# A change to a kernel

A Trainium2 kernel in raw Bass. Each change is traced through the code before it is run; then its result is given, and at the end why.

## The inputs

From the reference program:

~~~python
D_MODEL = 1024
BATCH = 1
SEQ = 256
DEPTH = 2
CHUNK = 64
EPS = 1e-6
F_MIN = 1e-6
DKA = 128
HA = D_MODEL // DKA
WA = HA * DKA
HB = 8
DKB = D_MODEL // HB
DVB = 2 * DKB
WB_QK = HB * DKB
WB_V = HB * DVB
ROPE_BASE = 10000.0
RET_GN_EPS = 1e-5
NC = 64
HC = D_MODEL // NC
WC = HC * NC
W_LORA = 64
A_LORA = 64
RWKV_GN_EPS = 64e-5
C_SHIFT = 3 * WC + 2 * W_LORA + 2 * A_LORA
IN_SIZES = (WA, WA, WA, WA, WA,
            WB_QK, WB_QK, WB_V, WB_V,
            C_SHIFT, WC,
            3 * D_MODEL)
IN_OFFSETS = tuple(int(v) for v in np.cumsum(IN_SIZES)[:-1])
N_IN = int(sum(IN_SIZES))
_first_inputs = first_inputs
_narrow_inputs = first_inputs
N_A_LAYERS = DEPTH // 2
N_B_LAYERS = DEPTH - N_A_LAYERS
D_FF = 2816
FFN_HALF = 0.5
MEM_TOKENS = 256
MEM_HEADS = 4
MEM_HEAD_DIM = 64
MEM_WIDTH = MEM_HEADS * MEM_HEAD_DIM
MIX_WIDTH = D_MODEL - MEM_WIDTH
CONV_CH = MIX_WIDTH
CONV_WIDTH = 3
MLA_HEADS = 6
QK_NOPE_DIM = 128
QK_ROPE_DIM = 64
V_HEAD_DIM = 128
Q_BLOCK = 128
def setup_inputs(seed=0):
    out = dict(first_inputs(seed))
    for name, value in second_inputs(seed + 1).items():
        if name != "x":
            out[name + "_2"] = value
    return out
def setup_inputs(seed=0):
    import zlib
    import numpy as np
    out = dict(_drawn_inputs(seed))
    spreads = {}
    factors = {'norm_g_2': 4.346,
     'mem_norm_g_2': 34.793,
     'g_mem_q_2': 42.979,
     'g_mem_k_2': 36.833,
     'g_q_lora_2': 36.054,
     'g_q_nope_2': 39.042,
     'g_q_rope_2': 63.225,
     'kv_norm_g_2': 36.483,
     'g_ckv_2': 45.263,
     'g_k_nope_2': 44.891,
     'g_k_rope_2': 57.421}
    for name, (base, spread) in spreads.items():
        noise = np.random.default_rng([zlib.crc32(name.encode()), seed]).standard_normal(out[name].shape)
        drawn = base * np.exp(spread * noise) if base else spread * noise
        out[name] = __import__('jax').numpy.asarray(drawn.astype(out[name].dtype))
    for name, factor in factors.items():
        out[name] = (out[name] * factor).astype(out[name].dtype)
    return out
~~~

## The kernel

This version passes the check below. Parts that the changes do not touch are left out, as marked.

~~~python
import math
from contextlib import ExitStack
import numpy as np
import concourse.bass as bass
from concourse import mybir
F32 = mybir.dt.float32
U32 = mybir.dt.uint32
I32 = mybir.dt.int32
ALU = mybir.AluOpType
ACT = mybir.ActivationFunctionType
AX = mybir.AxisListType
P = 128
D = 1024
T = 256
TT = T // P
KT = D // P
DEPTH = 2
HB = 8
DKA = 128
DVB = 256
# ... lines 21 to 24 left out
MIX = 768
MLA_H = 6
QR = 64
QLORA = 384
KVLORA = 256
MEM_H, MEM_D = 4, 64
EPS = 1e-6
# ... lines 32 to 57 left out
    cols, at = {}, 0
# ... lines 59 to 105 left out
    half = DKA // 2
# ... lines 107 to 126 left out
class Queue:
    def __init__(self, name, sem):
        self.name, self.sem, self.items = name, sem, []
        self.last = None
        self.before_next = []
        self.clock = 0.0
    def wait(self, *steps):
        self.before_next += [w for w in steps if w is not None]
    def do(self, fn, *after, chain=False):
# ... lines 136 to 138 left out
        if chain and self.last is not None:
            waits.append(self.last)
        step = Step(self)
        self.items.append((fn, waits, step))
        self.last = step
# ... lines 144 to 146 left out
    def dma(self, fn, sem_value, *after):
        def start(e):
            fn(e).then_inc(sem_value[0], 16)
        self.do(start, *after)
        return sem_value
    def count(self):
        for _, waits, _ in self.items:
# ... lines 154 to 158 left out
        for _, _, step in self.items:
# ... lines 160 to 177 left out
        self.base, self.size, self.at = base, size, base
class Stream:
    def __init__(self, part, tasks, before):
        self.part, self.tasks, self.before = part, list(tasks), before
# ... lines 182 to 186 left out
class Program:
    def __init__(self, nc, ctx, t):
        self.nc, self.ctx, self.t = nc, ctx, t
        def sb(name, n, dt=F32):
            return ctx.enter_context(nc.sbuf_tensor(name, [P, n], dt))
        def sem(name):
            return ctx.enter_context(nc.semaphore(name))
        self.sem = sem
        self.pe, self.dve, self.act, self.pool, self.sp = (
            Queue(n, sem(f"{n}_done")) for n in ("pe", "dve", "act", "pool", "sp"))
# ... lines 197 to 201 left out
        self.yT = sb("y_features", 2 * KT * T)
# ... lines 203 to 210 left out
        self.banks = [ctx.enter_context(nc.psum_tensor(f"bank{i}", [P, 512], F32)) for i in range(8)]
# ... lines 212 to 218 left out
    def ends(self):
        return [self.pe.last, self.dve.last, self.act.last, self.pool.last]
    def take(self, *shape):
        n = int(np.prod(shape))
        p = self.part
        assert p.at + n <= p.base + p.size, (p.at, n, p.base, p.size)
        a = self.arena_t[:, p.at:p.at + n]
        p.at += n
        return _view(a, shape)
    def bank(self):
        i = self.unused_banks.pop(0)
        return i, self.banks[i][:, :], self.bank_free[i]
    def release(self, i, *steps):
        self.bank_free[i] = list(steps)
        self.unused_banks.append(i)
    def const(self, name):
        o, n = CF[name]
        return self.cf[:, o:o + n]
# ... lines 237 to 239 left out
    def col(self, name, i=0):
        o = VC[name] + i
        return self.vec[:, o:o + 1]
    def load(self, dst, src, *after):
        s = self.sem(f"load{self.n_misc}")
        self.n_misc += 1
        return self.sp.dma(lambda e: e.dma_start(dst, src), (s, 16), *after)
    def weights(self, tensor, offset, kt, n):
        i = self.unused_slots.pop(0)
        self.slot_uses[i] += 1
        w = kt * n
        dst = self.ring[:, i * SLOT:i * SLOT + w]
        src = tensor[offset:offset + P * w].rearrange("(p f) -> p f", p=P)
        loaded = self.sp.dma(lambda e: e.dma_start(dst, src), (self.slot_sem[i], 16 * self.slot_uses[i]),
                             self.slot_reader[i])
        return i, dst.rearrange("p (k n) -> p k n", k=kt), loaded
# ... lines 256 to 258 left out
    def mm(self, out, lhsT, rhs, start, stop, *after):
        return self.pe.do(lambda e: e.matmul(out, lhsT, rhs, start=start, stop=stop, skip_group_check=True), *after)
    def transpose(self, out, in_, *after):
        eye = self.const("eye")
        return self.pe.do(lambda e: e.transpose(out, in_, eye), *after)
    def tt(self, q, out, a, b, op, *after):
        return q.do(lambda e: e.tensor_tensor(out, a, b, op), *after, chain=True)
    def ts(self, q, out, a, s1, op0, s2=None, op1=None, after=()):
        if op1 is None:
            return q.do(lambda e: e.tensor_scalar(out, a, s1, None, op0), *after, chain=True)
        return q.do(lambda e: e.tensor_scalar(out, a, s1, s2, op0, op1), *after, chain=True)
    def stt(self, out, a, s, b, op0, op1, *after):
        return self.dve.do(lambda e: e.scalar_tensor_tensor(out, a, s, b, op0, op1), *after, chain=True)
# ... lines 272 to 275 left out
    def activation(self, out, in_, func, *after, bias=None, scale=1.0, accum=None):
        kw = {}
        if bias is not None:
            kw["bias"] = bias
        if accum is not None:
            kw["accum_out"] = accum
        return self.act.do(lambda e: e.activation(out, in_, func, scale=scale, **kw), *after, chain=True)
# ... lines 283 to 285 left out
    def copy(self, q, out, in_, *after):
        if q is self.act:
            return q.do(lambda e: e.copy(out, in_), *after, chain=True)
        return q.do(lambda e: e.tensor_copy(out, in_), *after, chain=True)
    def memset(self, q, out, v, *after):
        return q.do(lambda e: e.memset(out, v), *after, chain=True)
    def rstd(self, out, in_, scale, eps, *after):
        s = self.ts(self.dve, out, in_, scale, ALU.mult, eps, ALU.add, after=after)
        r = self.activation(out, out, ACT.Sqrt, s)
        return self.dve.do(lambda e: e.reciprocal(out, out), r, chain=True)
def scratch_task(g, before):
    g.dve.wait(*before)
    g.act.wait(*before)
    g.pool.wait(*before)
def stage(g):
    g.part = Part(0, g.arena_size)
    g.scratch_free = g.ends()
    scratch_task(g, g.scratch_free)
def side_by_side(g, *streams):
    base, live = 0, []
    for size, tasks in streams:
        live.append(Stream(Part(base, size), tasks, g.ends()))
        base += size
    assert base <= g.arena_size, base
    while live:
        st = min(live, key=lambda st: max(g.pe.clock, st.ready_at))
        g.part = st.part
        if st.pieces is None:
            st.part.at = st.part.base
            st.pieces = st.tasks.pop(0)(st.before)
        try:
            st.ready_at = expected_start(next(st.pieces))
        except StopIteration as end:
            st.before, st.pieces, st.ready_at = end.value, None, 0.0
            if not st.tasks:
                live.remove(st)
def _view(a, shape):
    if len(shape) == 1:
        return a
# ... lines 325 to 356 stand in the diff
    for k0 in range(0, n_tiles, 2):
        b, bank, free = g.bank()
        ks = range(k0, min(k0 + 2, n_tiles))
        for j, k in enumerate(ks):
            for t in range(TT):
                tr = g.transpose(bank[:, j * T + t * P:j * T + (t + 1) * P], tile(k, t), free, ready)
        for j, k in enumerate(ks):
            done = g.ts(g.dve, out[:, k, :], bank[:, j * T:(j + 1) * T], g.col(gain, k), ALU.mult,
                        after=(tr, out_free))
        g.release(b, done)
    return done
def project_features(g, weight, x, x_ready, n_tiles, evacuate, kt=KT, c0=0, done=True):
    slot, w, loaded = weight
    for k0 in range(0, n_tiles, 2):
        b, bank, free = g.bank()
        m = min(2, n_tiles - k0)
        for j in range(m):
            for k in range(kt):
                c = c0 + (k0 + j) * P
                last = g.mm(bank[:, j * T:(j + 1) * T], w[:, k, c:c + P], x[:, k, :], k == 0, k == kt - 1,
                            free, loaded, x_ready)
                if k % 4 == 3 and (j, k) != (m - 1, kt - 1):
                    yield None
        if k0 + 2 >= n_tiles and done:
# ... lines 381 to 383 left out
def project_tokens(g, weight, x, x_ready, n, evacuate, kt=KT, c0=0, done=True):
    slot, w, loaded = weight
    for t in range(TT):
        b, bank, free = g.bank()
        for k in range(kt):
            last = g.mm(bank[:, 0:n], x[:, k, t * P:(t + 1) * P], w[:, k, c0:c0 + n], k == 0, k == kt - 1,
# ... lines 390 to 397 left out
    for _ in gen:
# ... lines 399 to 418 left out
class Layer:
    def __init__(self, g, l):
        self.g, self.l = g, l
        self.off, at = {}, 0
        for name, _, n in w_in_chunks():
            self.off[name] = (at, n)
            at += P * KT * n
    def w(self, name):
        at, n = self.off[name]
        return self.g.weights(self.g.t[f"w_in{self.l}"], at, KT, n)
def rwkv_codes(g, ly, h_ready):
    drain(shifted(g, ly, ly.w("codes"), 24, 2, g.codes, h_ready))
    return g.activation(g.codes[:, 0, :], g.codes[:, 0, :], ACT.Tanh, g.shift_done)
def shifted(g, ly, weight, tile0, n_tiles, out, h_ready, c0=0, done=True):
    l = ly.l
    def evacuate(b, bank, k0, last):
        m = bank.shape[1]
        for j in range(m):
            k = tile0 + k0 + j
            s = g.activation(out[:, k0 + j, :], bank[:, j, :], ACT.Copy, last, g.mu_ready,
                             scale=g.mu_rest[:, k:k + 1])
# ... lines 440 to 446 left out
    yield from project_features(g, weight, g.hT3, h_ready, n_tiles, evacuate, c0=c0, done=done)
def rwkv_quarter(g, ly, qt, h_ready, scratch_free):
    scratch_task(g, scratch_free)
    l, dve, pool, act = ly.l, g.dve, g.pool, g.act
    NT, NH = 2, 4
# ... lines 452 to 476 left out
    for t in range(TT):
        b, bank, free = g.bank()
        for n in range(NT):
            tr = g.transpose(bank[:, n * P:(n + 1) * P], v[:, n, t * P:(t + 1) * P], free, v_ready)
# ... lines 481 to 484 left out
    sq = g.tt(dve, ex, kk, kk, ALU.mult)
    yield sq
    for n0 in range(0, NT, 2):
        b, bank, free = g.bank()
        bank = bank.rearrange("p (j t) -> p j t", j=2)
# ... lines 490 to 494 left out
    for d in range(2):
        scores_read = pe_end
        for code, lora, loaded, bias, out in ((0, lora_w, lw, f"w0{d}{l}", sig), (1, lora_a, la, f"a0{d}{l}", a)):
# ... lines 498 to 549 left out
        for step, c in enumerate((0, 1) if d == 0 else (1, 0)):
# ... lines 551 to 553 left out
            xs = g.copy(dve, xT, g.const("eye").unsqueeze(1).to_broadcast([P, NH, P]))
            for h in range(NH):
                n, rows = h // 2, slice(64 * (h % 2), 64 * (h % 2) + 64)
                b, bank, free = g.bank()
                pair = kr[rows, n, c, :, :].rearrange("p s t -> p (s t)")
# ... lines 559 to 661 left out
    for n0 in range(0, NT, 2):
        b, bank, free = g.bank()
        bank = bank.rearrange("p (j t) -> p j t", j=2)
# ... lines 665 to 686 left out
    yT = g.y_of[branch]
    for n0 in range(0, n_tiles, 2):
        b, bank, free = g.bank()
# ... lines 690 to 703 left out
        g.y_ready[branch] = g.tt(dve, y, y, gate[:, n0:n0 + 2, :], ALU.mult)
        yield None
    return [tr, g.y_ready[branch]]
def hgrn_quarter(g, ly, qt, h_ready, scratch_free):
    scratch_task(g, scratch_free)
    l, dve, pool, act = ly.l, g.dve, g.pool, g.act
    NH = 2
# ... lines 711 to 714 left out
    at = g.take(TT, NH, P)
    cross = g.take(TT, NH, P)
    o = _view(bf.rearrange("p n t -> p (n t)"), (TT, NH * P))
    ss = g.take(TT * NH)
    totf, totb = g.take(NH * TT), g.take(NH * TT)
    done = {}
# ... lines 721 to 724 left out
    q_ready = done["q"]
    for d, (name, key, b_) in enumerate((("a_ff", kf, bf), ("a_fb", kb, bb))):
        def f_evacuate(b, bank, k0, last, d=d, key=key, b_=b_):
# ... lines 728 to 751 left out
        for src, dst, w in ((bf, k_, lf), (bb, tmp, lb)):
# ... lines 753 to 796 left out
    both = k_
    s = g.tt(dve, both, kf, kb, ALU.add)
    yield s
    b, bank, free = g.bank()
# ... lines 801 to 805 left out
    s_ = g.copy(act, at, bk, m)
    g.release(b, s_)
    diag = s_
    yield m
    for level in (P,) + LEVELS:
        ready = yield from scaled(level, m)
        yield ready
        b, bank, free = g.bank()
# ... lines 814 to 828 left out
        b, bank, free = g.bank()
# ... lines 830 to 836 left out
    sq = q_.rearrange("p n t -> p (n t)").rearrange("p (h v) -> p h v", v=P)
# ... lines 838 to 845 left out
def retention_quarter(g, ly, qt, h_ready, scratch_free):
    scratch_task(g, scratch_free)
    l, dve, pool, act = ly.l, g.dve, g.pool, g.act
    NH = 2
# ... lines 850 to 855 left out
    sq = _view(g.arena_t[:, g.part.base:g.part.base + 2 * NH * T], (TT * NH, DVB))
# ... lines 857 to 859 left out
        b, bank, free = g.bank()
        bank = bank.rearrange("p (j t) -> p j t", j=2)
# ... lines 862 to 868 left out
        def qk_evacuate(b, bank, k0, last, dst=dst):
# ... lines 870 to 872 left out
    for s_ in range(2):
        rotated = rotate((q, k)[s_], copied[s_])
        def v_evacuate(b, bank, t, last, s_=s_):
# ... lines 876 to 879 left out
    for s_ in range(2):
        def g_evacuate(b, bank, k0, last, s_=s_):
# ... lines 882 to 886 left out
        b, bank, free = g.bank()
        bank = bank.rearrange("p (j t) -> p j t", j=2)
# ... lines 889 to 893 left out
        b, bank, free = g.bank()
        bank = bank.rearrange("p (t v) -> p t v", t=TT)
# ... lines 896 to 903 left out
    dve.wait(os_)
# ... lines 905 to 908 left out
def branch_out(g, ly, branch, br, wname, kts, h_ready, scratch_free):
# ... lines 910 to 913 left out
    n_chunks = kts // KT
    m, s, gt = None, None, []
    for s_ in range(4):
        def m_evacuate(b, bank, k0, last, s=s):
            gt.append(g.activation(gates, bank, ACT.Sigmoid, last, s))
            g.release(b, gt[-1])
        yield from project_features(g, ly.w(f"m{br}{s_}"), g.hT3, h_ready, 2, m_evacuate)
        b, bank, free = g.bank()
        for c in range(n_chunks):
            slot, w, loaded = g.weights(g.t[wname], (s_ * n_chunks + c) * P * KT * 256, KT, 256)
            for j in range(2):
                for k in range(KT):
                    m = g.mm(bank[:, j * T:(j + 1) * T], w[:, k, j * P:(j + 1) * P],
                             g.y_of[branch][:, c * KT + k, :], k == 0 and c == 0 and j == 0,
                             k == KT - 1 and c == n_chunks - 1, free, loaded, g.y_ready[branch])
                    if k % 4 == 3 and (j, k) != (1, KT - 1):
# ... lines 930 to 934 left out
        mixed = g.mixT3[:, 2 * s_:2 * s_ + 2, :]
        if s_ not in g.mix_started:
            g.mix_started.add(s_)
# ... lines 938 to 940 left out
            g.tt(dve, mixed, mixed, part, ALU.add)
        g.release(b, s)
        yield None
    g.y_read[branch] = m
# ... lines 945 to 977 stand in the diff
        g.codes_ready = rwkv_codes(g, ly, h_ready)
        g.mix_started = set()
        rwkv = [lambda before, i=i: rwkv_quarter(g, ly, i, h_ready, before) for i in range(4)]
        rwkv.append(lambda before: branch_out(g, ly, "c", 2, f"w_c{l}", KT, h_ready, before))
        hgrn = [lambda before, i=i: hgrn_quarter(g, ly, i, h_ready, before) for i in range(4)]
        hgrn.append(lambda before: branch_out(g, ly, "a", 0, f"w_a{l}", KT, h_ready, before))
        ret = [lambda before, i=i: retention_quarter(g, ly, i, h_ready, before) for i in range(4)]
        ret.append(lambda before: branch_out(g, ly, "b", 1, f"w_b{l}", 2 * KT, h_ready, before))
        side_by_side(g, (RWKV_PART, rwkv), (HGRN_PART, hgrn), (RET_PART, ret))
        ready = into_residual(g, f"w_out{l}", g.mixT3, KT, 1.0, g.dve.last)
        g.mix_read = g.pe.last
    return ready
def final_norm(g, ready):
    stage(g)
# ... lines 992 to 1002 stand in the diff
        while out:
            yield out.pop(0)
    while out:
# ... lines 1006 to 1012 stand in the diff
    for c in range(FT):
        def evacuate(b, bank, k0, last, c=c):
            s = g.activation(silu[c % 2], bank[:, 0, :], ACT.Silu, last, used[c % 2])
            used[c % 2] = g.tt(g.dve, act_t[:, c, :], silu[c % 2], bank[:, 1, :], ALU.mult, s)
            g.release(b, used[c % 2])
        drain(project_features(g, g.weights(g.t[name + "w13"], c * P * KT * 256, KT, 256), g.hT3, h_ready, 2,
                               evacuate))
    return into_residual(g, name + "w2", act_t, FT, 0.5, g.dve.last)
def head_norm_features(g, src, n_tiles, ones, width, gain, out, sq, rs, ready, gain_step=0):
    dve = g.dve
    s = g.tt(dve, sq, src, src, ALU.mult, ready)
    for n0 in range(0, n_tiles, 2):
        b, bank, free = g.bank()
        m_ = min(2, n_tiles - n0)
        bk = bank.rearrange("p (j t) -> p j t", j=2)[:, 0:m_, :]
        for j in range(m_):
            m = g.mm(bk[:, j, :], g.const(ones), sq[:, n0 + j, :], True, True, free, s)
        g.release(b, g.rstd(rs[:, n0:n0 + m_, :], bk, 1.0 / width, EPS, m))
    return g.stt(out, src, g.col(gain), rs, ALU.mult, ALU.mult)
def softmax_rows(g, bank, n, p, stat, scale, m, bias=None):
    mx, sm = stat[:, 0:1], stat[:, 1:2]
    g.reduce(mx, bank, ALU.max, m)
    s = g.ts(g.dve, mx, mx, -scale, ALU.mult)
# ... lines 1036 to 1081 stand in the diff
    raw, sq, rs = g.take(2, T), g.take(2, T), g.take(2, T)
    for t in range(TT):
        s = g.activation(hn[:, t, :], mem[:, t, :], ACT.Square, ml, accum=ss[:, t:t + 1])
# ... lines 1085 to 1113 stand in the diff
                gc_ready = s
# ... lines 1115 to 1136 stand in the diff
    pi_ = g.take(TT)
    ang, n, r = g.take(TT, 32), g.take(TT, 32), g.take(TT, 32)
    pos = g.small[:, 128:130]
    pl = g.load(g.pos_i[:, :], g.t["positions"], g.scratch_free)
    g.copy(dve, pos, g.pos_i[:, :], pl)
    for t in range(TT):
        g.ts(dve, ang[:, t, :], g.const("inv_freq"), pos[:, t:t + 1], ALU.mult)
# ... lines 1144 to 1148 left out
    for out, turns, shift in ((g.sin_t, 0.0, 0.0), (g.cos_t, 0.25, math.pi / 2)):
        g.ts(dve, n, ang, 1.0 / (2 * math.pi), ALU.mult, turns, ALU.add)
        g.ts(dve, n, n, magic, ALU.add)
        g.ts(dve, n, n, magic, ALU.subtract)
        g.stt(r, n, -c1, ang, ALU.mult, ALU.add)
        g.stt(r, n, -c2, r, ALU.mult, ALU.add)
        g.stt(r, n, -c3, r, ALU.mult, ALU.add)
        if shift:
            g.ts(dve, r, r, shift, ALU.add)
        s = g.ts(dve, r, r, lim, ALU.min, -lim, ALU.max)
        a = g.activation(out, r, ACT.Sin, s)
        dve.wait(a)
    return a
def token_norm(g, src, groups, width, ss, sq, gain, out, ready):
    g.tt(g.dve, sq, src, src, ALU.mult, ready)
    g.reduce(ss, sq, ALU.add)
    g.rstd(ss, ss, 1.0 / width, EPS)
    shape = list(src.shape)
    s = g.tt(g.dve, out, src, ss.unsqueeze(2).to_broadcast(shape), ALU.mult)
    if gain is not None:
        s = g.tt(g.dve, out, out, gain.unsqueeze(1).to_broadcast(shape), ALU.mult)
    return s
def rope(g, z, heads, t, out, tmp, rope_ready):
    dve = g.dve
    cos = g.cos_t[:, t, :].unsqueeze(1).to_broadcast([P, heads, 32])
    sin = g.sin_t[:, t, :].unsqueeze(1).to_broadcast([P, heads, 32])
# ... lines 1175 to 1177 left out
    g.tt(dve, tmp, z2, sin, ALU.mult)
    g.tt(dve, o1, o1, tmp, ALU.subtract)
    g.tt(dve, o2, z2, cos, ALU.mult)
    g.tt(dve, tmp, z1, sin, ALU.mult)
    return g.tt(dve, o2, o2, tmp, ALU.add)
# ... lines 1183 to 1189 stand in the diff
    ss = g.take(8)
    kr, krr, tmp = g.take(TT, 64), g.take(TT, P), g.take(32)
    g_rope = g.take(64)
    ckvT = g.take(2, T)
    raw, sqk, rs = g.take(MLA_H, T), g.take(MLA_H, T), g.take(MLA_H, T)
    gl = g.load(g_rope, g.t["gk_rope"].partition_broadcast(P), g.scratch_free, g.dve.last, g.act.last)
    for c0, n_ in ((0, 256), (256, 64)):
        wt = g.weights(g.t["w_dkv"], c0 * P * KT, KT, n_)
        for b, bank, t, last in banks_of(project_tokens, g, wt, g.hT3, h_ready, n_):
            s = g.copy(g.act, c[:, t, c0:c0 + n_], bank, last)
            g.release(b, s)
    n = token_norm(g, c[:, :, 0:256], TT, 256, ss[:, 0:2], sq[:, :, 0:256], None, c[:, :, 0:256], s)
    token_norm(g, c[:, :, 256:320], TT, 64, ss[:, 2:4], sq[:, :, 256:320], g_rope, kr, gl)
# ... lines 1203 to 1206 left out
    b, bank, free = g.bank()
    for t in range(TT):
        tr = g.transpose(bank[:, t * P:(t + 1) * P], krr[:, t, :], free, r)
    krd = g.copy(g.act, krT, bank[:, 0:T], tr)
    g.release(b, krd)
    for b, bank, k0, last in banks_of(project_features, g, g.weights(g.t["w_ukv"], 0, 2, MIX), ckvT, ck, MLA_H, kt=2):
        s = g.copy(g.act, raw[:, k0:k0 + 2, :], bank, last)
        g.release(b, s)
    kn = head_norm_features(g, raw, MLA_H, "ones", 128, "kn_g", knT, sqk, rs, s)
    slot, w, loaded = g.weights(g.t["w_ukv"], P * 2 * MIX, 2, MIX)
    for c0, n_ in ((0, 512), (512, 256)):
        for b, bank, t, last in banks_of(project_tokens, g, (slot, w, loaded), ckvT, ck, n_, kt=2, c0=c0, done=n_ == 256):
# ... lines 1219 to 1268 stand in the diff
        for j in range(m_):
# ... lines 1270 to 1309 stand in the diff
    mem_v = g.mixT3[:, 2:4, :]
    krT = g.mixT3[:, 4, :]
    knT = g.yT3[:, KT:KT + 6, :]
    g.arena_size -= TT * MIX
    v = _view(g.arena_t[:, g.arena_size:g.arena_size + TT * MIX], (TT, MIX))
    for l in range(DEPTH):
# ... lines 1316 to 1328 stand in the diff
def build(nc, t, out, stop=None, dbg=None):
    with ExitStack() as ctx:
        g = Program(nc, ctx, t)
        g.codes_t = ctx.enter_context(nc.sbuf_tensor("codes", [P, 2 * T], F32))
        g.mu_t = ctx.enter_context(nc.sbuf_tensor("mu_rest", [P, 26], F32))
# ... lines 1334 to 1339 left out
        g.x3, g.hT3 = _view(g.x[:, :], (TT, D)), _view(g.hT[:, :], (KT, T))
        g.ya3 = _view(g.ya[:, :], (KT, T))
        g.yc3 = _view(g.yc[:, :], (KT, T))
        g.mixT3, g.yT3 = _view(g.mixT[:, :], (KT, T)), _view(g.yT[:, :], (2 * KT, T))
        g.x_loaded = g.load(g.x3, t["x"].rearrange("(t p) d -> p t d", p=P))
        g.vec_loaded = g.load(g.vec[:, :], t["vectors"])
        cf = g.load(g.cf[:, :], t["const_f"])
        cm = g.load(g.cm[:, :], t["const_m"])
        for q in (g.pe, g.dve, g.act, g.pool):
            q.wait(g.vec_loaded, cf, cm)
        g.scratch_free = []
        ready = block_one(g, 1 if stop == "layer0" else DEPTH)
        if stop is None:
            ready = final_norm(g, ready)
            ready = block_two(g, ready)
# ... lines 1355 to 1361 stand in the diff
            q.number()
        block = ctx.enter_context(nc.Block())
        @block.sync
        def _(e):
            g.sp.emit(e)
            e.wait_ge(stored, 16)
        @block.tensor
        def _(e):
            g.pe.emit(e)
        @block.vector
        def _(e):
            g.dve.emit(e)
        @block.scalar
        def _(e):
            g.act.emit(e)
        @block.gpsimd
        def _(e):
# ... lines 1379 to 1383 left out
def layout(inputs):
# ... lines 1385 to 1387 left out
    f["mem"] = a["mem_2"][0]
    f["positions"] = np.ascontiguousarray(a["positions_2"][0].reshape(TT, P).T)
    f["final_g"] = a["final_norm_g"]
    f["gk_rope"], f["gq_rope"] = a["g_k_rope_2"], a["g_q_rope_2"][0]
# ... lines 1392 to 1435 left out
    f["conv_in"] = np.concatenate([_tiles(w, 0, D, c, c + 256) for c in range(0, 2560, 256)])
    w = a["mla_w_in_2"][0]
    f["mla_in"] = np.concatenate([_tiles(w, 0, D, c, d) for c, d in ((0, 256), (256, QLORA), (QLORA, QLORA + 256))])
# ... lines 1439 to 1459 left out
~~~

## The check

Each version is built for the chip and then run in the instruction-level simulator with its race detector on. The run must end, and the outputs must be finite and agree with the reference within bounds. A version can fail by a data race, a semaphore race, a deadlock, NaN or inf, wrong values, a read of memory that it has not written, or a refusal by the build. The simulator fills memory that was never written with NaN and refuses most reads of bytes that still belong to an earlier tile.

## Change 1, to the kernel above

~~~diff
--- before.py
+++ after.py
@@ -325,32 +325,31 @@
     names = "abcdef"[:len(shape)]
     return a.rearrange(f"p ({' '.join(names)}) -> p {' '.join(names)}",
                        **{n: s for n, s in zip(names, shape)})
-def norm_features(g, src, gain, out, out_read, after=()):
+def norm_features(g, src, gain, out, out_read, ready):
     sq = g.take(TT, D)
     ss = g.take(TT)
     diag = g.take(TT, P)
+    one = g.take(1)
+    g.activation(one, g.const("ones")[:, 0:1], ACT.Sqrt)
+    banks = [g.bank() for _ in range(KT // 2)]
     for t in range(TT):
-        a = g.activation(sq[:, t, :], src[:, t, :], ACT.Square, *after, accum=ss[:, t:t + 1])
-    g.rstd(ss, ss, 1.0 / D, EPS, a)
-    for t in range(TT):
+        a = g.activation(sq[:, t, :], src[:, t, :], ACT.Square, ready[t], accum=ss[:, t:t + 1])
+        r = g.rstd(ss[:, t:t + 1], ss[:, t:t + 1], 1.0 / D, EPS, a)
         r = g.ts(g.dve, diag[:, t, :], g.const("eye"), ss[:, t:t + 1], ALU.mult)
-    done = [None, None]
-    for k0 in range(0, KT, 2):
-        b, bank, free = g.bank()
-        for j in range(2):
-            for t in range(TT):
-                m = g.mm(bank[:, j * T + t * P:j * T + (t + 1) * P], src[:, t, (k0 + j) * P:(k0 + j + 1) * P],
-                         diag[:, t, :], True, True, free, r)
-        i = (k0 // 2) % 2
-        for j in range(2):
-            if i == 0:
-                done[i] = g.ts(g.dve, out[:, k0 + j, :], bank[:, j * T:(j + 1) * T], g.col(gain, k0 + j), ALU.mult,
-                               after=(m, out_read))
-            else:
-                done[i] = g.activation(out[:, k0 + j, :], bank[:, j * T:(j + 1) * T], ACT.Copy, m, out_read,
-                                       scale=g.col(gain, k0 + j))
-        g.release(b, done[i])
-    return done
+        for k in range(KT):
+            b, bank, free = banks[k // 2]
+            o = (k % 2) * T + t * P
+            m = g.mm(bank[:, o:o + P], src[:, t, k * P:(k + 1) * P], diag[:, t, :], True, True, free, r)
+            if t < TT - 1 or k % 2 == 0:
+                continue
+            for j in (k - 1, k):
+                half = bank[:, (j % 2) * T:(j % 2) * T + T]
+                if (k // 2) % 2 == 0:
+                    s = even = g.ts(g.dve, out[:, j, :], half, g.col(gain, j), ALU.mult, after=(m, out_read))
+                else:
+                    s = odd = g.activation(out[:, j, :], half, ACT.Copy, m, out_read, scale=g.col(gain, j))
+            g.release(b, s)
+    return [even, odd]
 def transpose_features(g, tile, n_tiles, gain, out, ready):
     done = None
     out_free = g.pe.last
@@ -945,33 +944,35 @@
     return [m, dve.last]
 def into_residual(g, wname, src, k_tiles, scale, ready):
     held = [g.bank() for _ in range(4)]
+    ends = [None] * 4
     for k0 in range(0, k_tiles, 2):
         slot, w, loaded = g.weights(g.t[wname], k0 * P * D, 2, D)
         for t in range(TT):
             for s_ in range(2):
                 b, bank, free = held[2 * t + s_]
                 for k in range(2):
-                    m = g.mm(bank, src[:, k0 + k, t * P:(t + 1) * P], w[:, k, s_ * 512:(s_ + 1) * 512],
-                             k0 + k == 0, k0 + k == k_tiles - 1, free, loaded, ready)
+                    ends[2 * t + s_] = g.mm(bank, src[:, k0 + k, t * P:(t + 1) * P], w[:, k, s_ * 512:(s_ + 1) * 512],
+                                            k0 + k == 0, k0 + k == k_tiles - 1, free, loaded, ready)
         g.slot_done(slot)
+    done = [None] * TT
     for i, (b, bank, _) in enumerate(held):
         xs = g.x3[:, i // 2, (i % 2) * 512:(i % 2) * 512 + 512]
         if scale == 1.0:
-            s = g.tt(g.dve, xs, bank, xs, ALU.add, m)
+            done[i // 2] = g.tt(g.dve, xs, bank, xs, ALU.add, ends[i])
         else:
-            s = g.stt(xs, bank, scale, xs, ALU.mult, ALU.add, m)
-        g.release(b, s)
-    return s
+            done[i // 2] = g.stt(xs, bank, scale, xs, ALU.mult, ALU.add, ends[i])
+        g.release(b, done[i // 2])
+    return done
 def block_one(g, n_layers=DEPTH):
     lower_bounds(g)
-    ready = g.x_loaded
+    ready = [g.x_loaded] * TT
     g.y_of = {"c": g.yc3, "a": g.ya3, "b": g.yT3}
     g.y_read, g.y_ready = {"a": None, "b": None, "c": None}, {}
     g.mix_read = None
     for l in range(n_layers):
         ly = Layer(g, l)
         stage(g)
-        h_ready = norm_features(g, g.x3, f"norm_g{l}", g.hT3, g.pe.last, after=(ready,))
+        h_ready = norm_features(g, g.x3, f"norm_g{l}", g.hT3, g.pe.last, ready)
         a, b_ = VC[f"mu0{l}"], VC[f"mu1{l}"]
         g.tt(g.dve, g.mu_rest, g.vec[:, a:a + 26], g.vec[:, b_:b_ + 26], ALU.add)
         g.mu_ready = g.ts(g.dve, g.mu_rest, g.mu_rest, -1.0, ALU.mult, 1.0, ALU.add)
@@ -992,11 +993,9 @@
     gain, sq, ss = g.take(D), g.take(TT, D), g.take(TT)
     gl = g.load(gain, g.t["final_g"].partition_broadcast(P), g.scratch_free)
     for t in range(TT):
-        s = g.activation(sq[:, t, :], g.x3[:, t, :], ACT.Square, ready, accum=ss[:, t:t + 1])
+        s = g.activation(sq[:, t, :], g.x3[:, t, :], ACT.Square, ready[t], accum=ss[:, t:t + 1])
     g.rstd(ss, ss, 1.0 / D, EPS, s)
-    for t in range(TT):
-        r = g.stt(g.x3[:, t, :], g.x3[:, t, :], ss[:, t:t + 1], gain, ALU.mult, ALU.mult, gl)
-    return r
+    return [g.stt(g.x3[:, t, :], g.x3[:, t, :], ss[:, t:t + 1], gain, ALU.mult, ALU.mult, gl) for t in range(TT)]
 def banks_of(stage, *args, **kw):
     out = []
     for _ in stage(*args, lambda *bank: out.append(bank), **kw):
@@ -1006,7 +1005,7 @@
         yield out.pop(0)
 def ffn(g, name, gain, ready):
     stage(g)
-    h_ready = norm_features(g, g.x3, gain, g.hT3, g.pe.last, after=(ready,))
+    h_ready = norm_features(g, g.x3, gain, g.hT3, g.pe.last, ready)
     act_t = g.take(FT, T)
     silu = [g.take(T) for _ in range(2)]
     used = [None, None]
@@ -1036,46 +1035,47 @@
     e = g.activation(p, bank, ACT.Exp, s, bias=mx, scale=scale, accum=sm)
     g.dve.do(lambda q: q.reciprocal(sm, sm), e, chain=True)
     return e, g.ts(g.dve, p, p, sm, ALU.mult)
-def memory_attention(g, l, q_raw, q_ready, out, mem_kT, mem_v, kv_ready):
-    sq, rs, q = g.take(2, T), g.take(2, T), g.take(2, T)
+def memory_queries(g, l, weight, q, h_ready):
+    raw, sq, rs = g.take(2, T), g.take(2, T), g.take(2, T)
+    for b, bank, k0, last in banks_of(project_features, g, weight, g.hT3, h_ready, 2):
+        s = g.copy(g.act, raw, bank, last)
+        g.release(b, s)
+        yield s
+    return head_norm_features(g, raw, 2, "block_ones", MEM_D, f"mq_g{l}", q, sq, rs, s)
+def memory_heads(g, pair, q, q_ready, out, mem_kT, mem_v, kv_ready, out_free):
     ps = [g.take(T) for _ in range(2)]
     stat = [g.take(2) for _ in range(2)]
     pT = [g.take(2, T) for _ in range(2)]
-    qn = head_norm_features(g, q_raw, 2, "block_ones", MEM_D, f"mq_g{l}", q, sq, rs, q_ready)
-    out_free = g.pe.last
-    turn, pe_used, tr_used = 0, [None, None], [None, None]
-    ob, obank, ofree = None, None, None
-    for h in range(MEM_H):
-        rows = slice(64 * (h % 2), 64 * (h % 2) + 64)
+    tr_used = [None, None]
+    ob, obank, ofree = g.bank()
+    for h in (0, 1):
+        rows = slice(64 * h, 64 * h + 64)
         for t in range(TT):
-            i = turn % 2
-            turn += 1
             b, bank, free = g.bank()
-            m = g.mm(bank[:, 0:T], q[rows, h // 2, t * P:(t + 1) * P], mem_kT[rows, h // 2, :], True, True,
-                     free, qn, kv_ready)
-            g.act.wait(tr_used[i])
-            e, pr = softmax_rows(g, bank[:, 0:T], T, ps[i], stat[i], MEM_D ** -0.5, m)
+            m = g.mm(bank[:, 0:T], q[rows, pair, t * P:(t + 1) * P], mem_kT[rows, pair, :], True, True,
+                     free, q_ready, kv_ready)
+            g.act.wait(tr_used[t])
+            e, pr = softmax_rows(g, bank[:, 0:T], T, ps[t], stat[t], MEM_D ** -0.5, m)
             g.release(b, e)
+            yield pr
             b, bank, free = g.bank()
             for j in range(2):
-                tr = g.transpose(bank[:, j * P:(j + 1) * P], ps[i][:, j * P:(j + 1) * P], free, pr)
-            tr_used[i] = tr
-            c = g.copy(g.act, pT[h % 2][:, :, t * P:(t + 1) * P],
-                       bank[:, 0:2 * P].rearrange("p (j q) -> p j q", j=2), tr, pe_used[h % 2])
+                tr = g.transpose(bank[:, j * P:(j + 1) * P], ps[t][:, j * P:(j + 1) * P], free, pr)
+            tr_used[t] = tr
+            c = g.copy(g.act, pT[h][:, :, t * P:(t + 1) * P],
+                       bank[:, 0:2 * P].rearrange("p (j q) -> p j q", j=2), tr)
             g.release(b, c)
-        if h % 2 == 0:
-            ob, obank, ofree = g.bank()
+            yield c if t == TT - 1 else None
         for j in range(2):
-            m = g.mm(obank[rows, 0:T], mem_v[:, j, h * 64:(h + 1) * 64], pT[h % 2][:, j, :], j == 0, j == 1, ofree, c)
-        pe_used[h % 2] = m
-        if h % 2 == 1:
-            done = g.copy(g.act, out[:, h // 2, :], obank[:, 0:T], m, out_free)
-            g.release(ob, done)
-    return done
-def memory_kv(g, l, kT, v):
-    stage(g)
+            m = g.mm(obank[rows, 0:T], mem_v[:, j, (2 * pair + h) * 64:(2 * pair + h + 1) * 64], pT[h][:, j, :],
+                     j == 0, j == 1, ofree, c)
+    done = g.copy(g.act, out, obank[:, 0:T], m, out_free)
+    g.release(ob, done)
+    g.y_parts.append(done)
+    return [m, done]
+def memory_kv(g, l, kT, v, scratch_free):
     mem = g.take(TT, D)
-    ml = g.load(mem, g.t["mem"].rearrange("(t p) d -> p t d", p=P), g.scratch_free)
+    ml = g.load(mem, g.t["mem"].rearrange("(t p) d -> p t d", p=P), scratch_free)
     ss = g.take(TT)
     hn = g.take(TT, D)
     mT = g.take(KT, T)
@@ -1085,29 +1085,42 @@
     g.rstd(ss, ss, 1.0 / D, EPS, s)
     for t in range(TT):
         n = g.ts(g.dve, hn[:, t, :], mem[:, t, :], ss[:, t:t + 1], ALU.mult)
+    yield n
     m_ready = transpose_features(g, lambda k, t: hn[:, t, k * P:(k + 1) * P], KT, f"mem_g{l}", mT, n)
+    yield m_ready
     for b, bank, k0, last in banks_of(project_features, g, g.weights(g.t["w_mem"], l * P * KT * 512, KT, 256),
                                       mT, m_ready, 2):
         s = g.copy(g.act, raw, bank, last)
         g.release(b, s)
+        yield None
     kr = head_norm_features(g, raw, 2, "block_ones", MEM_D, f"mk_g{l}", kT, sq, rs, s)
     for b, bank, t, last in banks_of(project_tokens, g, g.weights(g.t["w_mem"], (2 * l + 1) * P * KT * 256, KT, 256),
                                      mT, m_ready, 256):
         s = g.copy(g.act, v[:, t, :], bank, last)
         g.release(b, s)
+        yield None
     return [kr, s]
-def conv_mixer(g, h_ready, yT, mem_kT, mem_v, kv_ready):
+def memory_task(g, pair, q, yT, kT, v, y_free, scratch_free):
+    scratch_task(g, scratch_free)
+    return (yield from memory_heads(g, pair, q, g.qm_ready, yT[:, 6 + pair, :], kT, v, g.kv_ready, y_free))
+def memory_stream(g, l, weight, kT, v, q, scratch_free):
+    scratch_task(g, scratch_free)
+    g.kv_ready = yield from memory_kv(g, l, kT, v, scratch_free)
+    g.qm_ready = yield from memory_queries(g, l, weight(), q, g.h_ready)
+    return [g.pe.last, g.dve.last, g.act.last]
+def conv_mixer(g, ready, gain, yT, scratch_free):
+    scratch_task(g, scratch_free)
     dve = g.dve
     CT = MIX // P
     u = g.take(CT, T + 2)
     gb = g.take(CT, T)
     gc = g.take(CT, T)
-    qm = g.take(2, T)
+    g.h_ready = norm_features(g, g.x3, gain, g.hT3, g.pe.last, ready)
+    yield g.h_ready[0]
     z = g.memset(g.pool, u[:, :, 0:2], 0.0)
-    tiles, at = [], 0
-    for c in range(10):
+    for c in range(9):
         wt = g.weights(g.t["conv_in"], c * P * KT * 256, KT, 256)
-        for b, bank, k0, last in banks_of(project_features, g, wt, g.hT3, h_ready, 2):
+        for b, bank, k0, last in banks_of(project_features, g, wt, g.hT3, g.h_ready, 2):
             n = c * 2
             if n < CT:
                 s = g.copy(g.act, gc[:, n:n + 2, :], bank, last)
@@ -1115,22 +1128,20 @@
             elif n < 2 * CT:
                 s = g.tt(dve, u[:, n - CT:n - CT + 2, 2:T + 2], bank, gc[:, n - CT:n - CT + 2, :], ALU.mult,
                          last, gc_ready)
-            elif n < 3 * CT:
+            else:
                 s = g.copy(g.act, gb[:, n - 2 * CT:n - 2 * CT + 2, :], bank, last)
                 gb_ready = s
-            else:
-                s = g.copy(g.act, qm, bank, last)
-                qm_ready = s
             g.release(b, s)
-    y_free = g.pe.last
+            yield None
     for n in range(CT):
         y = gc[:, n, :]
         g.ts(dve, y, u[:, n, 0:T], g.col("conv0", n), ALU.mult, after=(z,))
         g.stt(y, u[:, n, 1:T + 1], g.col("conv1", n), y, ALU.mult, ALU.add)
         g.stt(y, u[:, n, 2:T + 2], g.col("conv2", n), y, ALU.mult, ALU.add)
-        s = g.tt(dve, yT[:, n, :], y, gb[:, n, :], ALU.mult, gb_ready, y_free)
-    d = memory_attention(g, 0, qm, qm_ready, yT[:, CT:CT + 2, :], mem_kT, mem_v, kv_ready)
-    return [s, d]
+        s = g.tt(dve, yT[:, n, :], y, gb[:, n, :], ALU.mult, gb_ready, g.y_free)
+        yield None
+    g.y_parts.append(s)
+    return [last, s]
 def rope_tables(g):
     stage(g)
     dve = g.dve
@@ -1183,7 +1194,7 @@
 def shared_kv(g, ready, knT, krT, v):
     rope_ready = rope_tables(g)
     stage(g)
-    h_ready = norm_features(g, g.x3, "kv_g", g.hT3, g.pe.last, after=(ready,))
+    h_ready = norm_features(g, g.x3, "kv_g", g.hT3, g.pe.last, ready)
     dve = g.dve
     c = g.take(TT, 320)
     sq = g.take(TT, 320)
@@ -1219,50 +1230,50 @@
             s = g.copy(g.act, v[:, t, c0:c0 + n_], bank, last)
             g.release(b, s)
     return [krd, kn, s, rope_ready]
-def mla_mixer(g, h_ready, yT, knT, krT, v, shared_ready, mem_kT, mem_v, kv_ready):
+def mla_queries(g, ready, gain, keep, scratch_free):
+    scratch_task(g, scratch_free)
     dve = g.dve
+    qn, qrT = keep
+    g.h_ready = h_ready = norm_features(g, g.x3, gain, g.hT3, g.pe.last, ready)
+    yield h_ready[0]
     cq, sq = g.take(TT, QLORA), g.take(TT, QLORA)
     ss = g.take(TT * MLA_H)
-    qm = g.take(2, T)
     cqT = g.take(3, T)
-    qn, sqn, rs = g.take(MLA_H, T), g.take(MLA_H, T), g.take(MLA_H, T)
+    raw, sqn, rs = g.take(MLA_H, T), g.take(MLA_H, T), g.take(MLA_H, T)
     qr = g.take(TT, MLA_H * QR)
     qrr = g.take(TT, MLA_H * QR)
     tmp = g.take(MLA_H, 32)
     g_rope = g.take(QR)
-    qrT = g.take(3, T)
-    ps = [g.take(T) for _ in range(2)]
-    stat = [g.take(2) for _ in range(2)]
-    pT = [g.take(2, T) for _ in range(2)]
-    gl = g.load(g_rope, g.t["gq_rope"].partition_broadcast(P), g.scratch_free, g.dve.last, g.act.last)
+    gl = g.load(g_rope, g.t["gq_rope"].partition_broadcast(P), scratch_free)
     for c0, n_ in ((0, 256), (256, 128)):
         wt = g.weights(g.t["mla_in"], c0 * P * KT, KT, n_)
         for b, bank, t, last in banks_of(project_tokens, g, wt, g.hT3, h_ready, n_):
             s = g.copy(g.act, cq[:, t, c0:c0 + n_], bank, last)
             g.release(b, s)
-    for b, bank, k0, last in banks_of(project_features, g, g.weights(g.t["mla_in"], P * KT * QLORA, KT, 256), g.hT3,
-                                              h_ready, 2):
-        qm_ready = g.copy(g.act, qm, bank, last)
-        g.release(b, qm_ready)
+            yield None
     n = token_norm(g, cq, TT, QLORA, ss[:, 0:TT], sq, None, cq, s)
+    yield n
     cr = transpose_features(g, lambda k, t: cq[:, t, k * P:(k + 1) * P], 3, "qlora_g", cqT, n)
+    yield cr
     for n0, nt in ((0, 4), (4, 2)):
         wt = g.weights(g.t["w_uq"], n0 * P * QLORA, 3, nt * P)
         for b, bank, k0, last in banks_of(project_features, g, wt, cqT, cr, nt, kt=3):
-            s = g.copy(g.act, sqn[:, n0 + k0:n0 + k0 + 2, :], bank, last)
+            s = g.copy(g.act, raw[:, n0 + k0:n0 + k0 + 2, :], bank, last)
             g.release(b, s)
-    qraw = sqn
-    sq2 = g.take(MLA_H, T)
-    q_ready = head_norm_features(g, qraw, MLA_H, "ones", 128, "qn_g", qn, sq2, rs, s)
+            yield None
     wt = g.weights(g.t["w_uq"], MIX * QLORA, 3, MLA_H * QR)
     for b, bank, t, last in banks_of(project_tokens, g, wt, cqT, cr, MLA_H * QR, kt=3):
-        s = g.copy(g.act, qr[:, t, :], bank, last)
-        g.release(b, s)
+        s2 = g.copy(g.act, qr[:, t, :], bank, last)
+        g.release(b, s2)
+        yield None
+    g.q_ready = head_norm_features(g, raw, MLA_H, "ones", 128, "qn_g", qn, sqn, rs, s)
+    s = s2
     heads = qr.rearrange("p t (h d) -> p (t h) d", d=QR)
     token_norm(g, heads, TT * MLA_H, QR, ss, sq.rearrange("p t (h d) -> p (t h) d", d=QR), g_rope, heads, [s, gl])
     for t in range(TT):
         r = rope(g, qr[:, t, :].rearrange("p (h d) -> p h d", d=QR), MLA_H, t,
                  qrr[:, t, :].rearrange("p (h d) -> p h d", d=QR), tmp, None)
+    yield r
     for k0 in range(0, 3, 2):
         b, bank, free = g.bank()
         m_ = min(2, 3 - k0)
@@ -1270,40 +1281,47 @@
             for t in range(TT):
                 tr = g.transpose(bank[:, j * T + t * P:j * T + (t + 1) * P],
                                  qrr[:, t, (k0 + j) * P:(k0 + j + 1) * P], free, r)
-        qr_ready = g.copy(g.act, qrT[:, k0:k0 + m_, :], bank.rearrange("p (j t) -> p j t", j=2)[:, 0:m_, :], tr)
-        g.release(b, qr_ready)
+        g.qr_ready = g.copy(g.act, qrT[:, k0:k0 + m_, :], bank.rearrange("p (j t) -> p j t", j=2)[:, 0:m_, :], tr)
+        g.release(b, g.qr_ready)
+    return [tr, g.q_ready, g.qr_ready]
+def mla_heads(g, heads, keep, yT, knT, krT, v, shared_ready, y_free, scratch_free):
+    scratch_task(g, scratch_free)
+    dve = g.dve
+    qn, qrT = keep
     scale = (P + QR) ** -0.5
-    y_free = g.pe.last
-    turn, tr_used, pe_used = 0, [None, None], [None, None]
-    for h in range(MLA_H):
+    ps = [g.take(T) for _ in range(2)]
+    stat = [g.take(2) for _ in range(2)]
+    pT = g.take(2, T)
+    tr_used, pe_used = [None, None], None
+    for h in heads:
         rows = slice(64 * (h % 2), 64 * (h % 2) + 64)
         for t in range(TT):
-            i = turn % 2
-            turn += 1
             n_keys = (t + 1) * P
             qs = slice(t * P, (t + 1) * P)
             b, bank, free = g.bank()
-            g.mm(bank[:, 0:n_keys], qn[:, h, qs], knT[:, h, 0:n_keys], True, False, free, q_ready, shared_ready)
-            m = g.mm(bank[:, 0:n_keys], qrT[rows, h // 2, qs], krT[rows, 0:n_keys], False, True, qr_ready)
+            g.mm(bank[:, 0:n_keys], qn[:, h, qs], knT[:, h, 0:n_keys], True, False, free, g.q_ready, shared_ready)
+            m = g.mm(bank[:, 0:n_keys], qrT[rows, h // 2, qs], krT[rows, 0:n_keys], False, True, g.qr_ready)
             g.tt(dve, bank[:, t * P:n_keys], bank[:, t * P:n_keys], g.const("causal"), ALU.add, m)
-            g.act.wait(tr_used[i])
-            e, pr = softmax_rows(g, bank[:, 0:n_keys], n_keys, ps[i][:, 0:n_keys], stat[i], scale, None)
+            g.act.wait(tr_used[t])
+            e, pr = softmax_rows(g, bank[:, 0:n_keys], n_keys, ps[t][:, 0:n_keys], stat[t], scale, None)
             g.release(b, e)
+            yield pr
             b, bank, free = g.bank()
             for j in range(t + 1):
-                tr = g.transpose(bank[:, j * P:(j + 1) * P], ps[i][:, j * P:(j + 1) * P], free, pr)
-            tr_used[i] = tr
-            c = g.copy(g.act, pT[h % 2][:, 0:t + 1, qs],
-                       bank[:, 0:n_keys].rearrange("p (j q) -> p j q", j=t + 1), tr, pe_used[h % 2])
+                tr = g.transpose(bank[:, j * P:(j + 1) * P], ps[t][:, j * P:(j + 1) * P], free, pr)
+            tr_used[t] = tr
+            c = g.copy(g.act, pT[:, 0:t + 1, qs],
+                       bank[:, 0:n_keys].rearrange("p (j q) -> p j q", j=t + 1), tr, pe_used)
             g.release(b, c)
-        b, bank, free = g.bank()
-        g.mm(bank[:, 0:T], v[:, 0, h * P:(h + 1) * P], pT[h % 2][:, 0, :], True, False, free, c)
-        m = g.mm(bank[:, P:T], v[:, 1, h * P:(h + 1) * P], pT[h % 2][:, 1, P:T], False, True)
-        pe_used[h % 2] = m
+            yield c if t == TT - 1 else None
+        b, bank, free = g.bank()
+        g.mm(bank[:, 0:T], v[:, 0, h * P:(h + 1) * P], pT[:, 0, :], True, False, free, c)
+        pe_used = m = g.mm(bank[:, P:T], v[:, 1, h * P:(h + 1) * P], pT[:, 1, P:T], False, True)
         s = g.copy(g.act, yT[:, h, :], bank[:, 0:T], m, y_free)
         g.release(b, s)
-    d = memory_attention(g, 1, qm, qm_ready, yT[:, 6:8, :], mem_kT, mem_v, kv_ready)
-    return [s, d]
+        yield None
+    g.y_parts.append(s)
+    return [m, pr, s]
 def block_two(g, ready):
     yT = g.yT3[:, 0:KT, :]
     mem_kT = g.mixT3[:, 0:2, :]
@@ -1316,13 +1334,26 @@
         if l == 1:
             shared = shared_kv(g, ready, knT, krT, v)
         ready = ffn(g, f"f{l}0", f"n2_0{l}", ready)
-        kv_ready = memory_kv(g, l, mem_kT, mem_v)
-        stage(g)
-        h_ready = norm_features(g, g.x3, f"n2_1{l}", g.hT3, g.pe.last, after=(ready,))
+        g.y_free, g.y_parts = g.pe.last, []
+        gain, y_free = f"n2_1{l}", g.y_free
+        attention = [lambda before, i=i: memory_task(g, i, mem_q, yT, mem_kT, mem_v, y_free, before) for i in range(2)]
         if l == 0:
-            y_ready = conv_mixer(g, h_ready, yT, mem_kT, mem_v, kv_ready)
+            mem_q = g.yc3[:, 0:2, :]
+            side_by_side(
+                g, (9000, [lambda before: conv_mixer(g, ready, gain, yT, before)]),
+                (10300, [lambda before: memory_stream(g, 0, lambda: g.weights(g.t["conv_in"], 9 * P * KT * 256, KT, 256),
+                                                      mem_kT, mem_v, mem_q, before)] + attention))
         else:
-            y_ready = mla_mixer(g, h_ready, yT, knT, krT, v, shared, mem_kT, mem_v, kv_ready)
+            mem_q, keep = g.yc3[:, 0:2, :], (g.ya3[:, 0:MLA_H, :], g.yc3[:, 2:5, :])
+            side_by_side(
+                g, (11100, [lambda before: mla_queries(g, ready, gain, keep, before)]),
+                (9300, [lambda before: memory_stream(g, 1, lambda: g.weights(g.t["mla_in"], P * KT * QLORA, KT, 256),
+                                                     mem_kT, mem_v, mem_q, before)]))
+            side_by_side(
+                g, *[(1100, [lambda before, i=i: mla_heads(g, (i, i + 3), keep, yT, knT, krT, v, shared, y_free,
+                                                           before)]) for i in range(3)],
+                *[(1600, [task]) for task in attention])
+        y_ready = g.y_parts
         ready = into_residual(g, f"w_out2{l}", yT, KT, 1.0, y_ready)
         ready = ffn(g, f"f{l}1", f"n2_2{l}", ready)
     return ready
@@ -1355,7 +1386,7 @@
         elif stop == "block1":
             ready = final_norm(g, ready)
         stored = g.sem("stored")
-        g.sp.dma(lambda e: e.dma_start(out.rearrange("(t p) d -> p t d", p=P), g.x3), (stored, 16), ready)
+        g.sp.dma(lambda e: e.dma_start(out.rearrange("(t p) d -> p t d", p=P), g.x3), (stored, 16), *ready)
         for q in g.queues:
             q.count()
         for q in g.queues:
~~~

### Trace

1. Hunks in order.
- `norm_features`: per-tile `ready[t]`, a new `one` tile with a warm-up Sqrt, four banks taken at once, matmuls ordered t-outer.
- `into_residual`: per-bank `ends[i]`, returns `done[t]`; `block_one`, `final_norm`, `ffn`, `shared_kv` and the final store pass lists.
- `memory_attention` splits into `memory_queries` and `memory_heads(pair)`; `ob` is taken at the start; the `pe_used` waits go.
- `memory_kv` loses `stage(g)`; new `memory_task` and `memory_stream`.
- `conv_mixer` becomes a stream, 9 chunks, with its own `norm_features`.
- `mla_mixer` splits into `mla_queries` and `mla_heads`; one `pT`; `qn`, `qrT` move to `ya3` and `yc3`.
- `block_two`: `side_by_side` with parts 9000+10300, 11100+9300, 3×1100+2×1600.

2. `norm_features` PSUM. For k=0,t=0 `o`=0; k=1,t=0 `o`=256; k=0,t=1 `o`=128; k=7,t=1 `o`=384 in `banks[3]`. Every matmul is start and stop in one, so a later `first_mm` clears bits only; the Trainium skill, "PSUM — Partial Sum Buffer", states that unwritten bytes of the zero region keep their data. Evacuation happens at t=1 and odd k, after `m`, the bank's last write, and each bank has one reader engine. Later matmuls go to other banks. The final DVE write is k=5 (`even`), the final ACT write k=7 (`odd`); both are returned.

3. In-place hazards there. `ss[:, 1]` is accumulated on ACT after the chained Sqrt of `ss[:, 0]`; the columns are disjoint. `diag[:, t]` chains after the reciprocal. The matmul on `src[:, t]` waits `r`, which descends from `a`, which waits `ready[t]`. `one` is written by ACT from the loaded constant `ones`, behind the `act.wait` of `scratch_task`.

4. `into_residual`. In the last k0 trip, `ends[0]` is the last write to bank 0; PE then writes banks 1 to 3 only. `done[t]` is the second half's add, chained on DVE behind the first. PE reads `src`, never `x3`, so the early add overwrites nothing PE needs.

5. Space, in fp32 words per partition. `conv_mixer`: 1548+1536+1536+2048+2+256+1 = 6927 ≤ 9000. `memory_stream`: 2048+2+2048+2048+1536 = 7682, plus 1536 = 9218 ≤ 9300. That margin is 82 words: 36872 bytes against 37200. `mla_queries`: 2307+1536+12+768+4608+1536+192+64 = 11023 ≤ 11100, or 44092 bytes against 44400. `mla_heads`: 512+4+512 = 1028 ≤ 1100. `memory_heads`: 512+4+1024 = 1540 ≤ 1600. The assert `base <= g.arena_size` needs 20400 after the 1536 taken for `v`; the arena size is left out.

6. Does the removed `stage(g)` leave a gap? `side_by_side` hands `g.ends()` to each stream, and `scratch_task` puts those waits on DVE, ACT and Pool. The `mem` load and the `g_rope` load wait `scratch_free`, which is that list, so it holds the `dve.last` and `act.last` the old line named. The closing `ffn` calls `stage` again.

7. Are `g.h_ready`, `g.kv_ready`, `g.qm_ready` current when read? Stream 0 wins the first tie in `min` and sets `g.h_ready` before its first yield. At l=0 the attention tasks follow `memory_stream` in one stream; at l=1 they sit in the second `side_by_side`, after `g.q_ready` and `g.qr_ready` are set too.

8. Overwrites of shared tensors. `hT3` is rewritten under `out_read = g.pe.last`, taken when stream 0 starts, after the FFN's matmuls; the same PSUM page states that matmuls start and complete in program order. `yc3[0:2]`, `yc3[2:5]`, `ya3[0:6]` are disjoint, and their earlier PE readers lie before the `ends()` waits. `mem_q` is written by `head_norm_features` before either pair reads it behind `q_ready`.

9. Bank counts. Can `unused_banks.pop(0)` run dry? A bank is held across a yield only as `ob`, or through `banks_of`, which resumes the producer after the consumer's release; the consumer yields after `g.release`. A mid-bank `yield None` of `project_features` finds `out` empty and does not leave `banks_of`. Peak in the last group: two `ob` plus one transient. In the first groups, four banks in `norm_features` with none held. Eight suffice. Weight slots: a slot stays held across yields in `project_tokens` (t=0) and the 4-tile `w_uq` chunk, so two streams need two slots; `weight()` is popped lazily just before use. Each slot's reload waits `slot_reader`, a PE step issued earlier, so no cycle forms.

10. `memory_heads`. Is dropping `pe_used` safe? Each `pT[h]` is filled once per task; at l=0 pair 1's ACT writes wait `before = [m, done]` of pair 0, and at l=1 each pair is a stream with its own part. `ps[t]` at h=1 waits `tr_used[t]`. `stat[t]` at h=1 is rewritten by DVE `reduce`; its ACT reader `e` was waited by the reciprocal earlier on the DVE chain. Across tasks at l=0 DVE waits `done`, which follows `c`, `tr` and `pr`. In `obank`, h=0 writes partitions 0 to 63 and h=1 writes 64 to 127; both groups close within one piece, and `first_mm` touches only its own quadrants. The mem_v column for pair 1, h=1 is 192:256, matching old h=3.

11. `g.act.wait(tr_used[t])` is pending state on a shared queue. It is consumed by the Exp of `softmax_rows` in the same piece, with no yield between, so another stream cannot take it.

12. `mla_heads`. Streams hold heads (0,3), (1,4), (2,5). For the second head, t=0 copy into `pT[:, 0:1, 0:128]` waits `pe_used`, the previous head's last matmul. `pT[:, 1, 0:128]` is never written and never read: the second matmul reads `pT[:, 1, P:T]`. The output matmul waits `c` of t=1, chained behind t=0's copy. The score reduce has `m=None` but chains behind the causal add of the same piece. `rows` and `h // 2` for h=3 give 64:128 of tile 1, as before.

13. `y_parts`. At l=0 it holds the conv DVE step and two `done`; at l=1 three head copies and two `done`; each stream's last ACT step covers its earlier head by chaining. It is a flat list as before. `yT[:, 0:6]` writes wait `y_free`; its earlier readers precede the FFN.

14. `mla_queries` reorder. `head_norm_features` waits `s`, the last `raw` copy; `token_norm` waits `[s2, gl]`, a list the old line also passed, and `free` lists show nested waits are flattened. `sq` and `ss` reuse stays on the DVE chain, with the ACT Sqrt waited by each reciprocal. In `conv_mixer`, the in-place `gc` writes chain behind the DVE readers, and `u[:, :, 0:2]` is guarded by `z`, on Pool behind `scratch_task`.

15. Weighing. No fault follows from the printed lines. Each part fits its takes, and the open items are the unseen arena size against 20400 words and the ring depth. The riskiest new access is the single `pT` rewritten for a stream's second head, closed by `pe_used` in the `g.copy` wait. The forecast is a pass.

Verdict before the run: it passes the check (chance of passing: 77 in 100).

### Result

The version passed the check.

## Why change 1 passed

A near version failed with a data race:

~~~text
PsumBankConflict: PSUM bank conflict (core 0): DVE READ(bank0) and the earlier PE WRITE(bank0) both use PSUM bank 0, partitions 0-31, and nothing orders them: the earlier instruction is PE instruction #10 and engine DVE is only synchronized with PE instructions through #9.
Prior Instruction I-781 :  PE Matmult out=[dt.float32@bank0_set+384:[[512, 128], [1, 128]]] in=[dt.float32@arena_set+2178:[[23430, 128], [1, 128]], dt.float32@x_tokens_set+1152:[[2048, 128], [1, 128]]] start_tensor_calc=True stop_tensor_calc=True tile_size=(128, 128) tile_position=(0, 0)  update:S[pe_done]++1
[cut]
~~~

From that version to this one:

~~~diff
--- before.py
+++ after.py
@@ -341,12 +341,13 @@
             o = (k % 2) * T + t * P
             m = g.mm(bank[:, o:o + P], src[:, t, k * P:(k + 1) * P], diag[:, t, :], True, True, free, r)
-            if t == TT - 1:
-                src_ = bank[:, (k % 2) * T:(k % 2) * T + T]
+            if t < TT - 1 or k % 2 == 0:
+                continue
+            for j in (k - 1, k):
+                half = bank[:, (j % 2) * T:(j % 2) * T + T]
                 if (k // 2) % 2 == 0:
-                    s = even = g.ts(g.dve, out[:, k, :], src_, g.col(gain, k), ALU.mult, after=(m, out_read))
+                    s = even = g.ts(g.dve, out[:, j, :], half, g.col(gain, j), ALU.mult, after=(m, out_read))
                 else:
-                    s = odd = g.activation(out[:, k, :], src_, ACT.Copy, m, out_read, scale=g.col(gain, k))
-                if k % 2 == 1:
-                    g.release(b, s)
+                    s = odd = g.activation(out[:, j, :], half, ACT.Copy, m, out_read, scale=g.col(gain, j))
+            g.release(b, s)
     return [even, odd]
 def transpose_features(g, tile, n_tiles, gain, out, ready):
~~~

The tightest place is the evacuation in `norm_features`. Two feature tiles, k-1 and k, share one PSUM bank. In the t=1 trip of `banks[0]`, k=0 writes columns 128:256 and k=1 writes 384:512. The line `if t < TT - 1 or k % 2 == 0: continue` holds both reads back until odd k, so `after=(m, out_read)` names the bank's last matmul, and no PE write to that bank follows before `g.release`.

The near version read each half right after its own matmul (`if t == TT - 1:`). At k=0, DVE read columns 0:256 waiting only on that matmul, PE #9, while PE went on to k=1. The message names that write: I-781, out `bank0_set+384`, input `x_tokens_set+1152` = 1024 + 128 (t=1, k=1), PE #10 in the order t·8 + k + 1. The message is cut before it prints the DVE instruction, but the k=0 `g.ts` is the read of this bank that waits on PE #9 alone; the k=1 read waits on #10.

The rule comes from the Trainium skill, "PSUM — Partial Sum Buffer", and the message agrees: a PE write and another engine's read in the same bank and quadrant collide even on disjoint columns. The kernel before the change was protected by issuing all four matmuls of a bank before reading behind the last `m`. The chip was not run.

The trace in hindsight. The forecast was right. Step 2 decided it: "Evacuation happens at t=1 and odd k, after `m`, the bank's last write". Step 9's claim that the 4-tile `w_uq` chunk holds its slot across a yield stands, and the sums of step 5 recount. One clause of step 6 is false: `scratch_free` holds the `dve.last` and `act.last` from the start of `side_by_side`, while the old `g_rope` load named the later ones, taken after `norm_features`. No fault follows, because `g_rope` is a take of its own in the stream's part and the earlier users of those bytes lie before `g.ends()`. Step 9 rested on the left-out tails of `project_features` and `project_tokens`, and step 14 on the left-out wait handling in `Queue.do`. The pass settles the open doubts: the arena holds the 20400 words of parts, and the weight ring has enough slots.

To carry over. When matmuls for several tiles share one PSUM bank and quadrant and the loop order or evacuation point changes, check that every DVE or ACT read there is ordered with each of those matmuls, as here by waiting on the bank's last matmul, not only with the one that wrote the columns it reads.
